# A change to a kernel

A Trainium2 kernel in Tile. Each change is traced through the code before it is run; then its result is given, and at the end why.

## The inputs

From the reference program:

~~~python
D_MODEL = 2048
BATCH = 1
SEQ = 256
DEPTH = 2
D_GROUP = D_MODEL // 2
HEAD_DIM = 128
N_MLSTM = D_GROUP // HEAD_DIM
RWKV_HEAD = 64
N_RWKV = D_GROUP // RWKV_HEAD
N_RET = D_GROUP // HEAD_DIM
N_GDN = D_GROUP // HEAD_DIM
RWKV_DECAY_RANK = max(32, int(round(1.8 * D_GROUP ** 0.5 / 32)) * 32)
RWKV_AAA_RANK = RWKV_DECAY_RANK
RWKV_GATE_RANK = max(32, int(round(0.6 * D_GROUP ** 0.8 / 32)) * 32)
CONV_WIDTH = 4
CHUNK = 64
D_FF = ((8 * D_MODEL + 767) // 768) * 256
ALPHA = (2 * DEPTH) ** 0.25
BETA = (8 * DEPTH) ** -0.25
LN_EPS = 1e-5
RWKV_LN_EPS = 64e-5
ROPE_BASE = 10000.0
RET_GAMMA_BASE = 5.0
A_SIZES = (D_GROUP, D_GROUP, D_GROUP, D_GROUP, N_MLSTM, N_MLSTM)
B_SIZES = (D_GROUP, D_GROUP, D_GROUP, RWKV_DECAY_RANK, RWKV_AAA_RANK, RWKV_GATE_RANK)
C_SIZES = (D_GROUP, D_GROUP, D_GROUP, D_GROUP)
D_SIZES = (D_GROUP, D_GROUP, D_GROUP, D_GROUP, N_GDN, N_GDN)
A_COLS = sum(A_SIZES)
B_COLS = sum(B_SIZES)
C_COLS = sum(C_SIZES)
D_COLS = sum(D_SIZES)
~~~

The reference program's inputs, by name, type and shape:

~~~text
x: float32 [1, 256, 2048]
c: float32 [1, 2048]
positions: int32 [1, 256]
ada_w: float32 [2, 2, 2048, 6144]
ada_b: float32 [2, 2, 6144]
ln_g: float32 [2, 2, 2048]
ln_b: float32 [2, 2, 2048]
ab_w_in: float32 [1, 2048, 7472]
ab_w_out: float32 [1, 2048, 2048]
mlstm_conv_w: float32 [1, 4, 2048]
mlstm_gate_b: float32 [1, 16]
mlstm_norm_g: float32 [1, 1024]
rwkv_mu: float32 [1, 3360]
rwkv_w0: float32 [1, 1024]
rwkv_w2: float32 [1, 64, 1024]
rwkv_a0: float32 [1, 1024]
rwkv_a2: float32 [1, 64, 1024]
rwkv_g2: float32 [1, 160, 1024]
rwkv_k_k: float32 [1, 1024]
rwkv_k_a: float32 [1, 1024]
rwkv_r_k: float32 [1, 1024]
rwkv_ln_g: float32 [1, 1024]
rwkv_ln_b: float32 [1, 1024]
cd_w_in: float32 [1, 2048, 8208]
cd_w_out: float32 [1, 2048, 2048]
ret_norm_g: float32 [1, 1024]
gdn_conv_w: float32 [1, 4, 3072]
gdn_a_log: float32 [1, 8]
gdn_dt_bias: float32 [1, 8]
gdn_norm_g: float32 [1, 1024]
ffn_w_gate: float32 [2, 2048, 5632]
ffn_w_up: float32 [2, 2048, 5632]
ffn_w_down: float32 [2, 5632, 2048]
~~~

## The kernel

This version passes the check below. Parts that the changes do not touch are left out, as marked.

~~~python
import math
from contextlib import ExitStack
import numpy as np
import concourse.bass as bass
from concourse import mybir
F32 = mybir.dt.float32
F32R = mybir.dt.float32r
I32 = mybir.dt.int32
AF = mybir.ActivationFunctionType
ALU = mybir.AluOpType
AX = mybir.AxisListType
PSUM = bass.MemoryType.PSUM
DRAM = bass.MemoryType.DRAM
P = 128
T = 256
NT = T // P
D = 2048
KT = D // P
KG = D // 512
# ... lines 20 to 26 left out
LEVELS = (2, 4, 8, 16, 32, 64)
COLS = {}
# ... lines 29 to 34 left out
NCOLS = _n
# ... lines 36 to 42 left out
def constants():
# ... lines 44 to 50 left out
    after = ((u > 63) & (u <= t)).astype(np.float64) - ((u <= 63) & (u > t))
    before = ((u > 63) & (u < t)).astype(np.float64) - ((u <= 63) & (u >= t))
# ... lines 53 to 58 left out
    lev = []
# ... lines 60 to 76 left out
    for cols in columns:
# ... lines 78 to 82 left out
def lay_out(x, c, positions, ada_w, ada_b, ln_g, ln_b, ab_w_in, ab_w_out, mlstm_conv_w, mlstm_gate_b, mlstm_norm_g,
# ... lines 84 to 91 left out
    cols = np.zeros((P, NCOLS), np.float32)
# ... lines 93 to 119 left out
    tiles = sum([span(4 * g, 4) + span(KT + 4 * g, 4) for g in range(KG)], []) + span(2 * KT, KT)
# ... lines 121 to 127 left out
    tiles = sum([span(b0 + 1024 * j + 128 * c, 128) for c in range(8) for j in range(3)], [])
# ... lines 129 to 143 left out
    for l in range(2):
# ... lines 145 to 147 left out
        for n in THIRDS:
            dn.append(blocks(ffn_w_down[l][512 * k0:512 * (k0 + n)], [span(512 * j, 512) for j in range(4)]))
# ... lines 150 to 156 left out
class Trunk:
    def __init__(self, tc, ins, out, stack):
        self.tc, self.nc, self.ins, self.out = tc, tc.nc, ins, out
        def pool(name, bufs, **kw):
            return stack.enter_context(tc.tile_pool(name=name, bufs=bufs, **kw))
        self.fix = pool("fix", 1)
        self.raw_p = pool("raw", 3)
        self.split_p = pool("split", 3)
        self.h_p = pool("hp", 4)
        self.a_p = pool("ap", 5)
# ... lines 167 to 192 stand in the diff
        return self.mix.tile(shape, F32, tag=tag, bufs=bufs, name=self.name("v"))
    def col(self, name, i=0, rows=P, base=0):
        o, w = COLS[name]
        return self.cols[base:base + rows, o + i:o + i + 1]
    def con(self, name, rows=P):
        o, w = CONS[name]
        return self.cons[:rows, o:o + w]
    def setup(self):
        nc, fix = self.nc, self.fix
        self.cols = fix.tile([P, NCOLS], F32, name="cols_sb")
        nc.sync.dma_start(self.cols[:], self.ins["cols"])
        self.cons = fix.tile([P, NCONS], F32, name="cons_sb")
        nc.sync.dma_start(self.cons[:], self.ins["cons"])
        self.ident = self.con("ident")
        self.sc = fix.tile([P, D], F32, name="silu_c")
        nc.sync.dma_start(self.sc[:], self.ins["crow"].to_broadcast([P, D]))
        nc.scalar.activation(self.sc[:], self.sc[:], AF.Silu)
        o = COLS["mu_r"][0]
        self.keep = fix.tile([P, 27], F32, name="one_less_mu")
        nc.vector.tensor_scalar(self.keep[:], self.cols[:, o:o + 27], -1.0, 1.0, ALU.mult, ALU.add)
        self.nkk = fix.tile([P, 16], F32, name="minus_kk")
        nc.vector.tensor_scalar(self.nkk[:, 0:8], self.cols[:, COLS["k_k"][0]:COLS["k_k"][0] + 8], -1.0, None, ALU.mult)
        nc.vector.tensor_scalar(self.nkk[:, 8:16], self.cols[:, COLS["k_a"][0]:COLS["k_a"][0] + 8], -1.0, 1.0, ALU.mult, ALU.add)
        self.rows = fix.tile([P, 32], F32, name="rows_sb")
        nc.sync.dma_start(self.rows[:], self.ins["rows"].to_broadcast([P, 32]))
# ... lines 218 to 223 stand in the diff
            if self.ada_next < 192:
                self.ada_unit(self.ada_next, deep)
                self.ada_next += 1
    def ada_unit(self, u, deep):
# ... lines 228 to 230 left out
        if deep and i % 2:
            w = self.a8([P, D])
# ... lines 233 to 237 left out
        ob = COLS["adab"][0] + 48 * sub
        if i < 32:
# ... lines 240 to 242 left out
            s = slice(4 * g, 4 * g + 4)
            sh, sc, bi = self.sh[:, s], self.ab[:, s], self.ab[:, 16 + 4 * g:20 + 4 * g]
            v.tensor_tensor(sh, m[:, i - 7:i - 3], self.cols[:, ob + i - 7:ob + i - 3], ALU.add)
            v.scalar_tensor_tensor(sc, m[:, i - 3:i + 1], 1.0, self.cols[:, ob + i - 3:ob + i + 1], ALU.add, ALU.add)
            if sub == 0:
                v.tensor_copy(bi, sh)
            else:
                og, ol = COLS["lng"][0] + 16 * (sub - 1) + 4 * g, COLS["lnb"][0] + 16 * (sub - 1) + 4 * g
                v.tensor_tensor(bi, self.cols[:, ol:ol + 4], sc, ALU.mult)
# ... lines 252 to 267 stand in the diff
        return w
    def split(self, src, n, ahead=2000):
        nc = self.nc
        with self.tc.high_priority(offset=ahead):
            w = self.raw(src)
            parts = []
            for i in range(2):
                hi = self.split_p.tile([P, 1024], F32R, tag="hi", name=self.name("hi"))
                lo = self.split_p.tile([P, 1024], F32R, tag="lo", name=self.name("lo"))
                ws = w[:, 2 * n * i:2 * n * (i + 1)]
                nc.scalar.activation(hi[:, :2 * n], ws, AF.Copy)
                nc.vector.tensor_tensor(lo[:, :2 * n], ws, hi[:, :2 * n], ALU.subtract)
                parts.append((hi, lo))
        return parts
    def unit(self, src, n, act, banks, start, stop, ahead=2000):
        parts = self.split(src, n, ahead)
        mm = self.nc.tensor.matmul
        for i in range(2):
            hi, lo = parts[i]
            for t in range(NT):
                ts = slice(P * t, P * t + P)
                for j in range(2):
                    k = 2 * i + j
                    ah, al = act[:, 0, k, ts], act[:, 1, k, ts]
                    wh, wl = hi[:, n * j:n * j + n], lo[:, n * j:n * j + n]
                    o = banks[t][:, :n]
                    first = start and k == 0
                    mm(o, ah, wh, start=first, stop=False)
# ... lines 296 to 302 stand in the diff
            self.fill(ada)
        return banks
    def fill(self, rate):
        self.ada_credit = getattr(self, "ada_credit", 0.0) + rate
        while self.ada_credit >= 0.999 and self.ada_next < self.ada_limit:
            self.ada(1)
            self.ada_credit -= 1.0
    def scaled_into(self, act, k, src, scale):
        self.nc.scalar.activation(act[:, 0, k, :], src, AF.Copy, scale=scale)
# ... lines 312 to 316 left out
    def first_h(self, g):
        nc = self.nc
        act = self.h_p.tile([P, 2, 4, T], F32R, tag="h", name=self.name("h"))
        for k2 in range(2):
            h32 = self.t2([P, 2, T])
            x = self.t2([P, 2, T])
# ... lines 323 to 334 left out
        for _ in range(3):
# ... lines 336 to 420 left out
    def ffn(self, l, x, h):
# ... lines 422 to 424 left out
        rate = 48.0 / 88 if l == 0 else 16.0 / 64
        y = [self.y8([P, D]) for _ in range(NT)]
        stats = [self.tiny([P, 24], "st", 2) for _ in range(NT)]
        j0 = d0 = 0
        for third, m in enumerate(THIRDS):
            a = []
            for j in range(j0, j0 + m):
                u0 = (l * NFB + j) * 8
                banks = self.product([gu[u0 + i] for i in range(4)], 512, h, rate)
                gs = self.q4([P, NT, 512])
                for t in range(NT):
                    nc.scalar.activation(gs[:, t, :], banks[t][:], AF.Silu)
                banks = self.product([gu[u0 + 4 + i] for i in range(4)], 512, h, rate)
                act = self.a8([P, 2, 4, T], F32R)
                for t in range(NT):
                    nc.vector.tensor_tensor(gs[:, t, :], banks[t][:], gs[:, t, :], ALU.mult)
                    b = self.bank()
                    for k in range(4):
                        nc.tensor.transpose(b[:, P * k:P * k + P], gs[:, t, P * k:P * k + P], self.ident)
                    ts = slice(P * t, P * t + P)
                    bv = b[:].rearrange("p (k t) -> p k t", k=4)
# ... lines 446 to 451 stand in the diff
                if third == 0:
                    self.first_sum(y, banks, n)
                elif third == 1:
                    self.next_sum(y, banks, n)
                    self.residual(y, x, n)
                else:
                    self.last_sum(y, banks, n, stats)
# ... lines 459 to 493 stand in the diff
                                     fill=0.0, base=0, channel_multiplier=-1)
    def unit_diagonal(self, x, n):
        self.nc.gpsimd.affine_select(x, x, pattern=[[0, n], [1, P]], compare_op=ALU.not_equal, fill=1.0, base=0, channel_multiplier=-1)
    def shifted(self, out, src, mu, rows=P):
        o = COLS[mu[0]][0] + mu[1] - COLS["mu_r"][0]
        self.nc.scalar.activation(out, src, AF.Copy, scale=self.keep[:rows, o:o + 1])
        self.nc.vector.scalar_tensor_tensor(out[:, 1:T], src[:, 0:T - 1], self.col(*mu, rows=rows), out[:, 1:T], ALU.mult, ALU.add)
    def rwkv_low(self, banks):
        nc = self.nc
        z = self.q4([P, NT, 288])
        self.g16 = self.fix.tile([P, NT, 16], F32, name="gates")
        for t in range(NT):
            nc.scalar.activation(z[:, t, :], banks[t][:, 0:288], AF.Copy)
            nc.vector.tensor_tensor(self.g16[:, t, :], banks[t][:, 288:304], self.rows[:, 0:16], ALU.add)
        lr = self.q4([P, 3, T])
        self.lr = lr
        b = [self.bank(), self.bank()]
        for t in range(NT):
            nc.tensor.transpose(b[0][:64, P * t:P * t + P], z[:, t, 0:64], self.ident)
            nc.tensor.transpose(b[0][:96, T + P * t:T + P * t + P], z[:, t, 64:160], self.ident)
            nc.tensor.transpose(b[1][:, P * t:P * t + P], z[:, t, 160:288], self.ident)
        self.shifted(lr[:64, 0, :], b[0][:64, 0:T], ("mu_w", 0), 64)
        self.shifted(lr[:96, 1, :], b[0][:96, T:2 * T], ("mu_a", 0), 96)
        self.shifted(lr[:, 2, :], b[1][:, 0:T], ("mu_g", 0))
        nc.vector.memset(lr[64:65, 0, :], 1.0)
        nc.scalar.activation(lr[:64, 0, :], lr[:64, 0, :], AF.Tanh)
# ... lines 520 to 538 stand in the diff
                self.shifted(m[:], b[:, T * j:T * j + T], (("mu_r", "mu_k", "mu_v")[what], c))
                self.rkv[c, what] = m
    def rwkv_batch(self, i):
        nc = self.nc
        w = self.q4([P, 3, T])
        s = slice(T * i, T * i + T)
# ... lines 545 to 558 stand in the diff
        ct = c % 2
# ... lines 560 to 580 stand in the diff
        rho = B["rho"][:, :, 2 * ct:2 * ct + 2]
        v.tensor_scalar(rho, b[:, T:T + 4].rearrange("p (t h) -> p t h", t=NT), 1e-24, None, ALU.max)
# ... lines 583 to 599 stand in the diff
            nc.tensor.transpose(b[:, T + P * x:T + P * x + P], bk[:, ct, x, 0, :], self.ident)
        nc.scalar.activation(B["vb"][:, 0, :, P * ct:P * ct + P], tok(b[:, 0:T]), AF.Copy)
        nc.scalar.activation(B["bkt"][:, ct], b[:, T:2 * T].rearrange("p (x s) -> p x s", x=2), AF.Copy)
    def rwkv_heads(self, B):
        nc, v = self.nc, self.nc.vector
        mm = nc.tensor.matmul
        ar, bk, rho = B["ar"], B["bk"], B["rho"]
        mk = self.a8([P, 2, 8, P])
        rbkr = self.a8([P, 8, 2, P])
        heads = [(c, h) for c in range(2) for h in range(2)]
        for t in range(NT):
            for c, h in heads:
                r = slice(64 * h, 64 * h + 64)
                j = 4 * t + 2 * c + h
                b = self.bank()
                for x in range(2):
                    mm(b[:, T * x:T * x + T], bk[r, c, x, t, :], ar[r, c, t].rearrange("p x s -> p (x s)"), start=True, stop=True)
                nc.scalar.activation(mk[:, 0, j, :], b[:, 0:P], AF.Copy, scale=rho[:, t, 2 * c + h:2 * c + h + 1])
                nc.scalar.activation(mk[:, 1, j, :], b[:, 2 * P:3 * P], AF.Copy)
                v.tensor_copy(rbkr[:, j], b[:].rearrange("p (k x s) -> p k x s", k=2, x=2)[:, :, 1, :])
            js = slice(4 * t, 4 * t + 4)
# ... lines 621 to 627 stand in the diff
        for t in range(NT):
            xb = self.bank()
            for c, h in heads:
                d = 2 * c + h
                if t and h == 0:
                    mm(xb[:, P * c:P * c + P], ar[:, c, t, 0, :], s0[:, c, :], start=True, stop=False)
                mm(xb[:, 64 * d:64 * d + 64], mk[:, 1, 4 * t + d, :], V[:, t, 64 * d:64 * d + 64], start=t == 0, stop=t == 0 or h == 1)
            x = self.t1([P, T])
            nc.scalar.activation(x[:], xb[:, 0:T], AF.Copy)
            for d in range(4):
                mm(xb[:, T + 64 * d:T + 64 * d + 64], dt[:, 4 * t + d, :], x[:, 64 * d:64 * d + 64], start=True, stop=True)
            sa = self.t1([P, 4, 64])
            v.tensor_tensor(sa[:], xb[:, T:2 * T].rearrange("p (h i) -> p h i", h=4), rho[:, t, :].unsqueeze(2).to_broadcast([P, 4, 64]), ALU.mult)
            for c, h in heads:
                d = 2 * c + h
                o = yb[:, T * t + 64 * d:T * t + 64 * d + 64]
                if t and h == 0:
                    mm(yb[:, T * t + P * c:T * t + P * c + P], ar[:, c, t, 1, :], s0[:, c, :], start=True, stop=False)
                mm(o, rbkr[:, 4 * t + d, 1, :], V[:, t, 64 * d:64 * d + 64], start=t == 0, stop=False)
                mm(o, rbkr[:, 4 * t + d, 0, :], sa[:, d, :], start=False, stop=t == 0 or h == 1)
            if t == 0:
                sb = self.bank()
                for c, h in heads:
                    r, d = slice(64 * h, 64 * h + 64), 2 * c + h
# ... lines 652 to 658 stand in the diff
                    nc.scalar.activation(s0[r, c, 64 * h:64 * h + 64], sb[r, 64 * d:64 * d + 64], AF.Copy, scale=B["scol"][r, c:c + 1])
        mv, rs = self.tiny([P, 8, 2], "mv", 2), self.tiny([P, 8])
        for j in range(8):
            st = self.tiny([P, 6])
            v.bn_stats(st[:], yb[:, 64 * j:64 * j + 64])
            v.bn_aggr(mv[:, j, :], st[:])
        va = self.tiny([P, 8])
        v.tensor_scalar(va[:], mv[:, :, 1], 64e-5, None, ALU.add)
        self.rsqrt(rs[:], va[:], [P, 8])
        v.scalar_tensor_tensor(va[:], mv[:, :, 0], -1.0, rs[:], ALU.mult, ALU.mult)
        yn = self.t2([P, NT, T])
# ... lines 670 to 673 left out
        for c in range(2):
            for t in range(NT):
                nc.tensor.transpose(b[:, T * c + P * t:T * c + P * t + P], yn[:, t, P * c:P * c + P], self.ident)
        gb = self.bank()
        for c in range(2):
            cc = 2 * B["i"] + c
            o = self.t1([P, T])
            nc.scalar.activation(o[:], b[:, T * c:T * c + T], AF.Identity, bias=self.col("rlnb", cc), scale=self.col("rlng", cc))
            v.tensor_tensor(o[:], o[:], B["vb"][:, 1, c, :], ALU.add)
            g = gb[:, T * c:T * c + T]
            mm(g, B["w"][:, 2, P * c:P * c + P], self.lr[:, 2, :], start=True, stop=False)
            mm(g, B["w"][64:96, 1, P * c:P * c + P], self.lr[64:96, 1, :], start=False, stop=True)
            v.tensor_tensor(o[:], g, o[:], ALU.mult)
            self.into(self.yT[2 + cc // 4], slice(0, T), o[:], cc % 4)
# ... lines 688 to 694 stand in the diff
            h.append(self.first_h(g))
            for p in range(4):
                self.unit(srcs[p][g], 304 if p == 0 else 512, h[g], banks[p], g == 0, g == KG - 1, 0)
        return h, banks[:1] + [self.by_tokens(b) for b in banks[1:]]
    def rwkv(self, h, rate, early):
# ... lines 700 to 735 stand in the diff
                out = outs[i + j]
                nc.scalar.activation(out, o[:] if len(out.shape) == 2 else o[:].rearrange("p (t s) -> p t s", t=NT), AF.Silu)
    def heads_out(self, src, act, gname, tile0):
        nc = self.nc
        for i in range(0, 4, 2):
            b = self.bank()
            for j in range(2):
                for t in range(NT):
                    nc.tensor.transpose(b[:, T * j + P * t:T * j + P * t + P], src[:, t, P * (i + j):P * (i + j) + P], self.ident)
            for j in range(2):
                self.scaled_into(act, i + j, b[:, T * j:T * j + T], self.col(gname, tile0 + i + j))
    def mlstm_gates(self):
        nc, v, fix = self.nc, self.nc.vector, self.fix
        f = self.g16[:, :, 8:16]
        self.lf = fix.tile([P, NT, 8], F32, name="log_f")
        sp = self.tiny([P, NT, 8])
# ... lines 752 to 755 left out
        for t in range(NT):
            nc.tensor.transpose(b[:8, P * t:P * t + P], self.g16[:, t, 0:8], self.ident)
            nc.tensor.transpose(b[:8, T + P * t:T + P * t + P], self.lf[:, t, :], self.ident)
# ... lines 759 to 769 left out
    def mlstm_weights(self, h):
        nc = self.nc
        mm = nc.tensor.matmul
# ... lines 773 to 775 left out
        L = self.t1([P, NT, P])
        for t in range(NT):
            nc.gpsimd.tensor_scalar(L[:, t, :], sl, self.lf[:, t, h:h + 1], None, ALU.mult)
        b = self.bank()
        e = self.ident[:8, h:h + 1].to_broadcast([8, P])
        mm(b[:, 0:T], L[:, 0, :], tro, start=True, stop=False)
        mm(b[:, P:T], self.lf[:, 1, h:h + 1].to_broadcast([P, P]), tr, start=False, stop=False)
        mm(b[:, 0:T], e, self.mneg[:], start=False, stop=True)
        mm(b[:, T:T + P], L[:, 1, :], tr, start=True, stop=False)
        mm(b[:, T:T + P], e, self.mneg[:, P:T], start=False, stop=True)
        E = self.t2([P, 3, P])
# ... lines 787 to 795 left out
    def mlstm_group(self, g, w, h, rate):
        nc, v = self.nc, self.nc.vector
        mm = nc.tensor.matmul
# ... lines 799 to 805 stand in the diff
        for t, b in enumerate(product(2)):
            nc.scalar.activation(so[:, t, :], b[:], AF.Sigmoid)
        va = self.q4([P, NT, 4, P + 1])
        nc.gpsimd.memset(va[:, :, :, P:P + 1], 1.0)
        for t, b in enumerate(product(3)):
            nc.scalar.activation(va[:, t, :, 0:P], b[:].rearrange("p (h d) -> p h d", h=4), AF.Copy)
        nm = self.q4([P, NT, 4, P + 1])
        st = self.tiny([P, NT, 4, 2], "mv", 2)
        for j in range(4):
            E = self.mlstm_weights(4 * g + j)
            b = self.scores(qt[:, j, :], kt[:, j, :])
# ... lines 817 to 819 left out
            mm(b[:, 0:n], E[:, 0, :], va[:, 0, j, :], start=True, stop=True)
            mm(b[:, n:2 * n], E[:, 1, :], va[:, 0, j, :], start=True, stop=False)
            mm(b[:, n:2 * n], E[:, 2, :], va[:, 1, j, :], start=False, stop=True)
            nc.scalar.activation(nm[:, :, j, :], b[:, 0:2 * n].rearrange("p (t d) -> p t d", t=NT), AF.Copy)
            for t in range(NT):
                s6 = self.tiny([P, 6])
                v.bn_stats(s6[:], nm[:, t, j, 0:P])
                v.bn_aggr(st[:, t, j, :], s6[:])
        hs = slice(4 * g, 4 * g + 4)
# ... lines 829 to 842 left out
        self.yT[g] = self.a8([P, 2, 4, T], F32R)
        self.heads_out(so, self.yT[g], "mng", 4 * g)
    def gdn_gates(self, banks):
        nc, v, fix = self.nc, self.nc.vector, self.fix
        shape = [P, NT, 8]
# ... lines 848 to 866 left out
    def gdn_group(self, g, product, rest):
        nc, v = self.nc, self.nc.vector
        mm = nc.tensor.matmul
        hs = slice(4 * g, 4 * g + 4)
# ... lines 871 to 873 left out
        vt = self.q4([P, 4, T])
        self.conv(product(), [vt[:, j, :] for j in range(4)], "gconv", 16 + 4 * g)
        b = self.bank()
        for j in range(4):
            sq = self.t2([P, NT, 2, P])
            nc.scalar.activation(sq[:], kq[:, j], AF.Square)
            for t in range(NT):
                for x in range(2):
                    o = 8 * x + 4 * t + j
                    mm(b[:, o:o + 1], sq[:, t, x, :], self.con("ones")[:, 0:1], start=True, stop=True)
        shape = [P, NT, 4]
        ss = self.tiny([P, 2, NT, 4])
        rn = self.tiny([P, 2, NT, 4], "rn", 2)
        v.tensor_scalar(ss[:], b[:, 0:16].rearrange("p (x t h) -> p x t h", x=2, t=NT), 1e-6, None, ALU.add)
        self.rsqrt(rn[:].rearrange("p x t h -> p (x t h)"), ss[:].rearrange("p x t h -> p (x t h)"), [P, 16])
        nk, wt, wn = (self.tiny(shape, n, 2) for n in ("nk", "wt", "wn"))
        v.tensor_tensor(nk[:], ss[:, 0], rn[:, 0], ALU.mult)
        v.tensor_tensor(wt[:], rn[:, 0], rn[:, 0], ALU.mult)
        v.tensor_tensor(wt[:], wt[:], self.beta[:, :, hs], ALU.mult)
        v.tensor_scalar(wn[:], wt[:], -1.0, None, ALU.mult)
        xv = self.q4([P, NT, 4, P])
        for t in range(NT):
            b = self.bank()
            for j in range(4):
                nc.tensor.transpose(b[:, P * j:P * j + P], vt[:, j, P * t:P * t + P], self.ident)
            v.tensor_tensor(xv[:, t], b[:].rearrange("p (h d) -> p h d", h=4), nk[:, t, :].unsqueeze(2).to_broadcast([P, 4, P]), ALU.mult)
        ktok = self.t2([P, 4, P])
        b = self.bank()
        for j in range(4):
            nc.tensor.transpose(b[:, P * j:P * j + P], kq[:, j, 0, 0, :], self.ident)
        nc.scalar.activation(ktok[:], b[:].rearrange("p (h d) -> p h d", h=4), AF.Copy)
        ma = self.a8([P, 2, 8, P])
        sl, tr = self.con("sl"), self.con("tr")
# ... lines 907 to 913 stand in the diff
            nc.scalar.activation(gam[:], gb[:].rearrange("p (h s) -> p h s", h=4), AF.Exp)
            for i in range(0, 4, 2):
                b = self.bank()
                for j in range(2):
                    mm(b[:, T * j:T * j + T], kq[:, i + j, t, 0, :], kq[:, i + j, t].rearrange("p x s -> p (x s)"), start=True, stop=True)
                bv = b[:].rearrange("p (j x s) -> p j x s", j=2, x=2)
                for j in range(2):
                    v.scalar_tensor_tensor(ma[:, 0, 4 * t + i + j, :], bv[:, j, 0, :], wn[:, t, i + j:i + j + 1], gam[:, i + j, :], ALU.mult, ALU.mult)
                v.tensor_tensor(ma[:, 1, 4 * t + i:4 * t + i + 2, :], bv[:, :, 1, :], gam[:, i:i + 2, :], ALU.mult)
            js = slice(4 * t, 4 * t + 4)
# ... lines 924 to 930 stand in the diff
        o = self.q4([P, NT, 4, P])
        S = None
        for t in range(NT):
            if t:
                b = self.bank()
                for j in range(4):
                    mm(b[:, P * j:P * j + P], kq[:, j, t, 0, :], S[:, j, :], start=True, stop=True)
                for j in range(4):
                    ng = self.tiny([P, 1])
                    v.tensor_scalar(ng[:], self.egc[:, 1, 4 * g + j:4 * g + j + 1], -1.0, None, ALU.mult)
                    v.scalar_tensor_tensor(xv[:, t, j, :], b[:, P * j:P * j + P], ng[:], xv[:, t, j, :], ALU.mult, ALU.add)
                b = self.bank()
                for j in range(4):
                    mm(b[:, P * j:P * j + P], kq[:, j, t, 1, :], S[:, j, :], start=True, stop=True)
                v.tensor_tensor(o[:, t], four(b), bc(self.egc[:, 1, hs]), ALU.mult)
            b = self.bank()
            for j in range(4):
                mm(b[:, P * j:P * j + P], dt[:, 4 * t + j, :], xv[:, t, j, :], start=True, stop=True)
            wv = self.t2([P, 4, P])
            v.tensor_tensor(wv[:], four(b), bc(wt[:, t, :]), ALU.mult)
            b = self.bank()
            for j in range(4):
                mm(b[:, P * j:P * j + P], ma[:, 1, 4 * t + j, :], wv[:, j, :], start=True, stop=True)
            if t:
                v.tensor_tensor(o[:, t], four(b), o[:, t], ALU.add)
            else:
                nc.scalar.activation(o[:, t], four(b), AF.Copy)
                v.tensor_tensor(wv[:], wv[:], bc(self.egc[:, 2, hs]), ALU.mult)
                b = self.bank()
                for j in range(4):
                    mm(b[:, P * j:P * j + P], ktok[:, j, :], wv[:, j, :], start=True, stop=True)
# ... lines 962 to 968 stand in the diff
        v.tensor_tensor(x[:], rn[:, 1], rn[:, 1], ALU.mult)
        v.tensor_tensor(x[:], x[:], ms[:], ALU.mult)
        v.tensor_scalar(x[:], x[:], 1.0 / (DH * DH), 1e-6, ALU.mult, ALU.add)
        self.rsqrt(s[:], x[:], shape)
# ... lines 973 to 978 left out
        self.yT[2 + g] = self.a8([P, 2, 4, T], F32R)
        self.heads_out(sz, self.yT[2 + g], "gdng", 4 * g)
    def rotations(self):
        nc, v = self.nc, self.nc.vector
        pi = self.fix.tile([P, NT], I32, name="positions")
        nc.sync.dma_start(pi[:], self.ins["pos"])
        pf = self.fix.tile([P, NT], F32, name="positions_f")
        v.tensor_copy(pf[:], pi[:])
        self.cos = self.fix.tile([P, NT, 64], F32, name="cos")
        self.sin = self.fix.tile([P, NT, 64], F32, name="sin")
        a, k = self.t1([P, NT, 64]), self.t1([P, NT, 64])
        for t in range(NT):
            v.tensor_scalar(a[:, t, :], self.con("freq"), pf[:, t:t + 1], None, ALU.mult)
        magic = 1.5 * 2.0 ** 23
        v.tensor_scalar(k[:], a[:], 1.0 / (2.0 * math.pi), magic, ALU.mult, ALU.add)
# ... lines 994 to 997 left out
        for c in (c1, c2, c3):
            v.scalar_tensor_tensor(a[:], k[:], -c, a[:], ALU.mult, ALU.add)
        v.tensor_scalar(a[:], a[:], math.pi, -math.pi, ALU.min, ALU.max)
        nc.scalar.activation(self.sin[:], a[:], AF.Sin)
        v.scalar_tensor_tensor(a[:], a[:], -1.0, a[:], ALU.mult, ALU.max)
        v.tensor_scalar(a[:], a[:], -1.0, math.pi / 2, ALU.mult, ALU.add)
# ... lines 1004 to 1029 stand in the diff
        nc, v = self.nc, self.nc.vector
        mm = nc.tensor.matmul
        qt = self.rotated(product())
        kt = self.rotated(product())
        sg = self.q4([P, NT, 512])
        for t, b in enumerate(product()):
            nc.scalar.activation(sg[:, t, :], b[:], AF.Silu)
        vv = self.q4([P, NT, 512])
        for t, b in enumerate(product()):
            nc.scalar.activation(vv[:, t, :], b[:], AF.Copy)
        o = self.q4([P, NT, 4, P])
        mv = self.tiny([P, NT, 4, 2], "mv", 2)
        for j in range(4):
            tab = self.t2([P, 384])
            nc.sync.dma_start(tab[:], self.ins["ret"][4 * g + j])
            b = self.scores(qt[:, j, :], kt[:, j, :])
            v.tensor_tensor(tab[:], b[:, 0:384], tab[:], ALU.mult)
            b = self.bank()
            d = slice(P * j, P * j + P)
            mm(b[:, 0:P], tab[:, 0:P], vv[:, 0, d], start=True, stop=True)
            mm(b[:, P:T], tab[:, P:T], vv[:, 0, d], start=True, stop=False)
            mm(b[:, P:T], tab[:, T:T + P], vv[:, 1, d], start=False, stop=True)
# ... lines 1052 to 1064 left out
        self.yT[g] = self.a8([P, 2, 4, T], F32R)
        self.heads_out(sg, self.yT[g], "retng", 4 * g)
    def mixer_ab(self, h, rate, early):
        self.yT = {}
        self.rwkv(h, rate, early)
        self.mlstm_gates()
        for g in range(2):
            self.mlstm_group(g, self.ins["w_ab"], h, rate)
    def mixer_cd(self, h, rate):
        self.yT = {}
        w = self.ins["w_z0"]
        self.gdn_gates(self.product([w[i] for i in range(KG)], 272, h, rate))
        self.rotations()
        w = self.ins["w_cd"]
        at = [0]
        def product():
            u = at[0]
            at[0] += KG
            return self.product([w[u + i] for i in range(KG)], 512, h, rate)
        def z23():
            w = self.ins["w_z1"]
            for t, b in enumerate(self.product([w[i] for i in range(KG)], 256, h, rate)):
                self.nc.scalar.activation(self.sz[0][:, t, T:2 * T], b[:, 0:T], AF.Silu)
        def z47():
            self.sz.append(self.q4([P, NT, 512]))
            for t, b in enumerate(product()):
                self.nc.scalar.activation(self.sz[1][:, t, :], b[:], AF.Silu)
        self.gdn_group(0, product, z23)
        self.gdn_group(1, product, z47)
        for g in range(2):
# ... lines 1095 to 1100 stand in the diff
            for n in range(4):
                u = 8 * half + 2 * n
                banks = self.product([w[u], w[u + 1]], 512, acts, 0.0)
                if half == 0:
                    self.first_sum(y, banks, n)
                    self.residual(y, x, n)
                else:
                    self.last_sum(y, banks, n, stats)
        return self.norm(y, stats, sub)
def body(tc, ins, out):
    with ExitStack() as stack:
        k = Trunk(tc, ins, out, stack)
        k.setup()
        k.ada_limit = 32
# ... lines 1115 to 1121 stand in the diff
        k.mixer_cd(h, 48.0 / 64)
        x, h = k.mix_out(ins["o_cd"], x, 2)
        k.ffn(1, x, h)
OUT = "y_out"
def kernel(**inputs):
# ... lines 1127 to 1131 left out
    ins = {k: nc.dram_tensor(k, a.shape, mybir.dt.from_np(a.dtype), kind="ExternalInput").ap() for k, a in arrays.items()}
    out = nc.dram_tensor(OUT, (T, D), F32, kind="ExternalOutput").ap()
# ... lines 1134 to 1136 left out
    return r.results[0][OUT].reshape(1, T, D)
~~~

## The check

Each version is built for the chip and then run in the instruction-level simulator with its race detector on. The run must end, and the outputs must be finite and agree with the reference within bounds. A version can fail by a data race, a semaphore race, a deadlock, NaN or inf, wrong values, a read of memory that it has not written, or a refusal by the build. The simulator fills memory that was never written with NaN and refuses most reads of bytes that still belong to an earlier tile. Tile gives a tile its slot at its first write; tiles of one tag take their slots in the order in which the code first writes them, while other ready work may be reordered; a deadlock over slots is found when the kernel is built.

## Change 1, to the kernel above

~~~diff
--- before.py
+++ after.py
@@ -167,26 +167,27 @@
         self.y_p = pool("yp", 3)
         self.mix = pool("mix", 1)
         self.ps_g = pool("psg", 4, space=PSUM)
-        self.ps_m = pool("psm", 4, space=PSUM)
+        self.ps_m = pool("psm", 3, space=PSUM)
+        self.ps_c = pool("psc", 1, space=PSUM)
         self.dram = pool("scratch", 1, space=DRAM)
         self.n = 0
     def name(self, s):
         self.n += 1
         return f"{s}_{self.n}"
-    def bank(self, gemm=False):
-        if gemm:
-            return self.ps_g.tile([P, 512], F32, tag="g", name=self.name("g"))
-        return self.ps_m.tile([P, 512], F32, tag="m", name=self.name("m"))
+    def bank(self, kind="m"):
+        return {"g": self.ps_g, "c": self.ps_c, "m": self.ps_m}[kind].tile([P, 512], F32, tag=kind, name=self.name(kind))
     def a8(self, shape, dt=F32):
         return self.a_p.tile(shape, dt, tag="a", name=self.name("a"))
     def y8(self, shape):
         return self.y_p.tile(shape, F32, tag="y", name=self.name("y"))
     def q4(self, shape):
-        return self.mix.tile(shape, F32, tag="q4", bufs=5, name=self.name("q"))
+        return self.mix.tile(shape, F32, tag="q4", bufs=7, name=self.name("q"))
     def t2(self, shape):
         return self.mix.tile(shape, F32, tag="t2", bufs=4, name=self.name("t"))
     def t1(self, shape):
-        return self.mix.tile(shape, F32, tag="t1", bufs=5, name=self.name("s"))
+        return self.mix.tile(shape, F32, tag="t1", bufs=4, name=self.name("s"))
+    def f1(self, shape):
+        return self.mix.tile(shape, F32, tag="f1", bufs=3, name=self.name("f"))
     def own(self, shape, tag, bufs):
         return self.mix.tile(shape, F32, tag=tag, bufs=bufs, name=self.name(tag))
     def tiny(self, shape, tag="tiny", bufs=12):
@@ -218,6 +219,7 @@
         self.sh = fix.tile([P, 32], F32, name="shift_scale")
         self.ab = fix.tile([P, 32], F32, name="affine")
         self.mod = fix.tile([P, 48], F32, name="modulation")
+        self.g1 = fix.tile([P, 16], F32, name="one_and_gate")
         self.ada_next = 0
     def ada(self, count, deep=False):
         for _ in range(count):
@@ -252,16 +254,17 @@
                 v.tensor_tensor(bi, bi, sh, ALU.add)
                 v.tensor_tensor(sc, self.cols[:, og:og + 4], sc, ALU.mult)
             return
-        if i == 32:
-            self.gate = self.y8([P, D])
         if i % 4 == 3:
-            g1 = self.tiny([P, 4])
-            v.scalar_tensor_tensor(g1[:], m[:, i - 3:i + 1], 1.0, self.cols[:, ob + i - 3:ob + i + 1], ALU.add, ALU.add)
-            b = self.bank()
+            v.scalar_tensor_tensor(self.g1[:, i - 35:i - 31], m[:, i - 3:i + 1], 1.0, self.cols[:, ob + i - 3:ob + i + 1], ALU.add, ALU.add)
+    def gate_rows(self):
+        gate = self.y8([P, D])
+        for n in range(4):
+            b = self.bank("c")
             for j in range(4):
-                nc.tensor.matmul(b[:, P * j:P * j + P], g1[:, j:j + 1].to_broadcast([P, P]), self.ident, start=True, stop=True)
-            o = P * (i - 35)
-            nc.scalar.activation(self.gate[:, o:o + 512], b[:], AF.Copy)
+                k = 4 * n + j
+                self.nc.tensor.matmul(b[:, P * j:P * j + P], self.g1[:, k:k + 1].to_broadcast([P, P]), self.ident, start=True, stop=True)
+            self.nc.scalar.activation(gate[:, 512 * n:512 * n + 512], b[:], AF.Copy)
+        return gate
     def raw(self, src):
         w = self.raw_p.tile([P, 2048], F32, tag="raw", name=self.name("raw"))
         self.nc.sync.dma_start(w[:, :src.shape[-1]], src)
@@ -296,7 +299,7 @@
                     mm(o, ah, wl, start=False, stop=False)
                     mm(o, al, wh, start=False, stop=stop and k == 3)
     def product(self, srcs, n, acts, ada=0.0):
-        banks = [self.bank(True) for _ in range(NT)]
+        banks = [self.bank("g") for _ in range(NT)]
         m = len(srcs)
         for i, s in enumerate(srcs):
             self.unit(s, n, acts[i], banks, i == 0, i == m - 1)
@@ -446,6 +449,8 @@
                     nc.scalar.activation(act[:, 0, :, ts], bv, AF.Copy)
                     nc.vector.tensor_tensor(act[:, 1, :, ts], bv, act[:, 0, :, ts], ALU.subtract)
                 a.append(act)
+            if third == 1:
+                self.gate = self.gate_rows()
             for n in range(4):
                 u0 = l * 44 + d0 + n * m
                 banks = self.product([dn[u0 + i] for i in range(m)], 512, a, 0.0)
@@ -459,35 +464,42 @@
             j0 += m
             d0 += 4 * m
         return self.norm(y, stats, sub)
-    def inverses(self, mt):
+    def inverses(self, mt, dd):
         nc, v = self.nc, self.nc.vector
-        dd = self.a8([P, 2, 8, P])
         d, dt = dd[:, 0], dd[:, 1]
-        m2 = self.con("m2").unsqueeze(1).to_broadcast([P, 4, P])
-        for i in range(2):
+        halves = [slice(0, 4), slice(4, 8)]
+        m2, m2t = (self.con(n).unsqueeze(1).to_broadcast([P, 4, P]) for n in ("m2", "m2t"))
+        four = lambda x: x.rearrange("p (h t) -> p h t", h=4)
+        for hs in halves:
             b = self.bank()
             for j in range(4):
-                nc.tensor.transpose(b[:, P * j:P * j + P], mt[:, 4 * i + j, :], self.ident)
-            v.tensor_tensor(d[:, 4 * i:4 * i + 4, :], b[:].rearrange("p (h t) -> p h t", h=4), m2, ALU.mult)
-        nc.gpsimd.tensor_tensor(dt, mt, self.con("m2t").unsqueeze(1).to_broadcast([P, 8, P]), ALU.mult)
+                nc.tensor.transpose(b[:, P * j:P * j + P], mt[:, hs.start + j, :], self.ident)
+            v.tensor_tensor(d[:, hs, :], four(b[:]), m2, ALU.mult)
+            nc.gpsimd.tensor_tensor(dt[:, hs, :], mt[:, hs, :], m2t, ALU.mult)
         lev = self.con("lev")
-        for n, b in enumerate(LEVELS):
-            dv = d.rearrange("p h (n two b) -> p h n two b", two=2, b=b)
-            pb = self.bank()
-            for j in range(8):
-                nc.tensor.matmul(pb[:, 64 * j:64 * j + 64], mt[:, j, :], dv[:, j, :, 0, :], start=True, stop=True)
-            p = self.own([P, 8, 64], "P", 1)
-            v.tensor_tensor(p[:], pb[:].rearrange("p (h s) -> p h s", h=8),
-                            lev[:, 64 * n:64 * n + 64].unsqueeze(1).to_broadcast([P, 8, 64]), ALU.mult)
-            qb = self.bank()
-            for j in range(8):
-                nc.tensor.matmul(qb[:, 64 * j:64 * j + 64], dt[:, j, :], p[:, j, :], start=True, stop=True)
-            v.tensor_tensor(dv[:, :, :, 0, :], qb[:].rearrange("p (h n b) -> p h n b", h=8, b=b), dv[:, :, :, 0, :], ALU.add)
-            for i in range(2):
-                tb = self.bank()
+        for n, size in enumerate(LEVELS):
+            dv = d.rearrange("p h (n two b) -> p h n two b", two=2, b=size)
+            mask = lev[:, 64 * n:64 * n + 64].unsqueeze(1).to_broadcast([P, 4, 64])
+            b, p = [], []
+            for hs in halves:
+                x = self.bank()
                 for j in range(4):
-                    nc.tensor.transpose(tb[:, P * j:P * j + P], d[:, 4 * i + j, :], self.ident)
-                nc.scalar.activation(dt[:, 4 * i:4 * i + 4, :], tb[:].rearrange("p (h t) -> p h t", h=4), AF.Copy)
+                    nc.tensor.matmul(x[:, 64 * j:64 * j + 64], mt[:, hs.start + j, :], dv[:, hs.start + j, :, 0, :], start=True, stop=True)
+                b.append(x)
+            for x in b:
+                p.append(self.own([P, 4, 64], "P", 2))
+                v.tensor_tensor(p[-1][:], four(x[:, 0:256]), mask, ALU.mult)
+            for hs, x, y in zip(halves, b, p):
+                for j in range(4):
+                    nc.tensor.matmul(x[:, 256 + 64 * j:320 + 64 * j], dt[:, hs.start + j, :], y[:, j, :], start=True, stop=True)
+            for hs, x in zip(halves, b):
+                o = dv[:, hs, :, 0, :]
+                v.tensor_tensor(o, x[:, 256:512].rearrange("p (h n b) -> p h n b", h=4, b=size), o, ALU.add)
+            for hs in halves:
+                x = self.bank()
+                for j in range(4):
+                    nc.tensor.transpose(x[:, P * j:P * j + P], d[:, hs.start + j, :], self.ident)
+                nc.scalar.activation(dt[:, hs, :], four(x[:]), AF.Copy)
         return dt
     def keep_upper(self, x, dims, strict):
         self.nc.gpsimd.affine_select(x, x, pattern=[[0, n] for n in dims] + [[1, P]], compare_op=ALU.is_gt if strict else ALU.is_ge,
@@ -520,19 +532,17 @@
         nc.scalar.activation(lr[64:96, 1, :], lr[64:96, 1, :], AF.Sigmoid)
         nc.scalar.activation(lr[:, 2, :], lr[:, 2, :], AF.Sigmoid)
     def by_tokens(self, banks):
-        zt = []
-        for t in range(NT):
-            z = self.own([P, 512], "zt", 6)
-            self.nc.scalar.activation(z[:], banks[t][:], AF.Copy)
-            zt.append(z)
+        zt = self.q4([P, NT, 512])
+        for t in range(NT):
+            self.nc.scalar.activation(zt[:, t, :], banks[t][:], AF.Copy)
         return zt
     def rwkv_tiles(self, zt, block):
         nc = self.nc
         for i in range(0, 4, 2):
-            b = self.bank()
+            b = self.bank("c")
             for j in range(2):
                 for t in range(NT):
-                    nc.tensor.transpose(b[:, T * j + P * t:T * j + P * t + P], zt[t][:, P * (i + j):P * (i + j) + P], self.ident)
+                    nc.tensor.transpose(b[:, T * j + P * t:T * j + P * t + P], zt[:, t, P * (i + j):P * (i + j) + P], self.ident)
             for j in range(2):
                 c, what = divmod(4 * block + i + j, 3)
                 m = self.own([P, T], "z", 4)
@@ -545,14 +555,14 @@
         nc.sync.dma_start(w[:65, 0, :], self.ins["lw"][:, s])
         nc.sync.dma_start(w[:96, 1, :], self.ins["la"][:, s])
         nc.sync.dma_start(w[:, 2, :], self.ins["lg"][:, s])
-        b = self.bank()
+        b = self.bank("c")
         for t in range(NT):
             nc.tensor.matmul(b[:, T * t:T * t + T], self.lr[:65, 0, P * t:P * t + P], w[:65, 0, :], start=True, stop=True)
-        sg = self.t2([P, NT, T])
+        sg = self.own([P, NT, T], "b2", 3)
         nc.scalar.activation(sg[:], b[:].rearrange("p (t c) -> p t c", t=NT), AF.Sigmoid)
         arbk = self.y8([P, 2, 2, 2, 256])
         return dict(i=i, w=w, sg=sg, ar=arbk[:, 0].rearrange("p c t (x s) -> p c t x s", x=2),
-                    bk=arbk[:, 1].rearrange("p c x (t s) -> p c x t s", t=2), vb=self.q4([P, 2, 2, T]), bkt=self.t2([P, 2, 2, P]),
+                    bk=arbk[:, 1].rearrange("p c x (t s) -> p c x t s", t=2), vb=self.q4([P, 2, 2, T]), bkt=self.own([P, 2, 2, P], "b2", 3),
                     rho=self.tiny([P, NT, 4], "rho", 2), scol=self.tiny([P, 2], "scol", 2))
     def rwkv_front(self, B, c):
         nc, v = self.nc, self.nc.vector
@@ -560,21 +570,21 @@
         rm, km, vm = (self.rkv.pop((c, j)) for j in range(3))
         tok = lambda x: x.rearrange("p (t s) -> p t s", t=NT)
         ar, bk, w = B["ar"], B["bk"], B["w"]
-        b = self.bank()
+        b = self.bank("c")
         for t in range(NT):
             nc.tensor.matmul(b[:, T * t:T * t + T], B["sg"][:, t, P * ct:P * ct + P], self.con("cum"), start=True, stop=True)
         gg = self.own([P, NT, 2, P], "gg", 1)
         bv = b[:].rearrange("p (t x s) -> p t x s", t=NT, x=2)
         nc.scalar.activation(gg[:], bv, AF.Exp)
-        gi = self.t1([P, NT, P])
+        gi = self.f1([P, NT, P])
         nc.scalar.activation(gi[:], bv[:, :, 0, :], AF.Exp, scale=-1.0)
         v.reciprocal(B["scol"][:, ct:ct + 1], gg[:, 1, 1, 0:1])
         v.tensor_tensor(B["scol"][:, ct:ct + 1], B["scol"][:, ct:ct + 1], gg[:, 0, 0, P - 1:P], ALU.mult)
-        b = self.bank()
+        b = self.bank("c")
         nc.tensor.matmul(b[:, 0:T], w[:64, 1, P * ct:P * ct + P], self.lr[:64, 1, :], start=True, stop=True)
-        a = self.t1([P, T])
+        a = self.f1([P, T])
         nc.scalar.activation(a[:], b[:, 0:T], AF.Sigmoid, bias=self.col("a0", c))
-        sq = self.t1([P, T])
+        sq = self.f1([P, T])
         nc.scalar.activation(sq[:], km[:], AF.Square, scale=self.col("k_k", c))
         for t in range(NT):
             nc.tensor.matmul(b[:, T + 2 * t:T + 2 * t + 2], sq[:, P * t:P * t + P], self.con("hsel"), start=True, stop=True)
@@ -583,17 +593,17 @@
         v.reciprocal(rho, rho)
         v.scalar_tensor_tensor(ar[:, ct, :, 0, :], tok(km[:]), self.nkk[:, c:c + 1], gg[:, :, 1, :], ALU.mult, ALU.mult)
         v.tensor_tensor(ar[:, ct, :, 1, :], tok(rm[:]), gg[:, :, 0, :], ALU.mult)
-        kp = self.t1([P, T])
+        kp = self.f1([P, T])
         v.tensor_scalar(kp[:], a[:], self.col("k_a", c), self.nkk[:, 8 + c:9 + c], ALU.mult, ALU.add)
         v.tensor_tensor(kp[:], kp[:], km[:], ALU.mult)
         v.tensor_tensor(bk[:, ct, 1], tok(kp[:]), gi[:], ALU.mult)
         v.scalar_tensor_tensor(a[:], km[:], self.col("k_k", c), a[:], ALU.mult, ALU.mult)
         v.tensor_tensor(bk[:, ct, 0], tok(a[:]), gi[:], ALU.mult)
         v.scalar_tensor_tensor(kp[:], rm[:], self.col("r_k", c), kp[:], ALU.mult, ALU.mult)
-        b = self.bank()
+        b = self.bank("c")
         nc.tensor.matmul(b[:, 0:T], self.con("bones"), kp[:], start=True, stop=True)
         v.tensor_tensor(B["vb"][:, 1, ct, :], b[:, 0:T], vm[:], ALU.mult)
-        b = self.bank()
+        b = self.bank("c")
         for t in range(NT):
             nc.tensor.transpose(b[:, P * t:P * t + P], vm[:, P * t:P * t + P], self.ident)
         for x in range(2):
@@ -621,7 +631,7 @@
             self.keep_upper(mk[:, :, js, :], [2, 4], True)
             self.unit_diagonal(mk[:, 0, js, :], 4)
             self.keep_upper(rbkr[:, js], [4, 2], False)
-        dt = self.inverses(mk[:, 0])
+        dt = self.inverses(mk[:, 0], self.y8([P, 2, 8, P]))
         V = B["vb"][:, 0]
         yb = self.bank()
         s0 = None
@@ -652,7 +662,7 @@
                     o = sb[:, 64 * d:64 * d + 64]
                     mm(o, B["bkt"][:, c, 1, :], V[:, 0, 64 * d:64 * d + 64], start=True, stop=False)
                     mm(o, B["bkt"][:, c, 0, :], sa[:, d, :], start=False, stop=True)
-                s0 = self.own([P, 2, P], "s0", 1)
+                s0 = self.t1([P, 2, P])
                 nc.gpsimd.memset(s0[:], 0.0)
                 for c, h in heads:
                     r, d = slice(64 * h, 64 * h + 64), 2 * c + h
@@ -688,7 +698,7 @@
     def first_products(self):
         w, low = self.ins["w_ab"], self.ins["w_low"]
         srcs = [[low[i] for i in range(KG)]] + [[w[4 * b + i] for i in range(KG)] for b in range(3)]
-        banks = [[self.bank(p < 2) for _ in range(NT)] for p in range(4)]
+        banks = [[self.bank(k) for k in kinds] for kinds in ("gg", "gg", "mm", "mc")]
         h = []
         for g in range(KG):
             self.ada(8, True)
@@ -700,36 +710,34 @@
         self.rkv = {}
         self.rwkv_low(early[0])
         w = self.ins["w_ab"]
+        tokens = early[1:]
         B = None
-        c = 0
-        for blk in range(6):
-            zt = early[1 + blk] if blk < 3 else self.by_tokens(self.product([w[4 * blk + i] for i in range(KG)], 512, h, rate))
-            self.rwkv_tiles(zt, blk)
-            while c < 8 and 3 * c + 2 < 4 * blk + 4:
-                if c % 2 == 0:
-                    B = self.rwkv_batch(c // 2)
+        c = made = 0
+        for i in range(4):
+            while len(tokens) < (3, 3, 5, 6)[i]:
+                blk = len(tokens)
+                tokens.append(self.by_tokens(self.product([w[4 * blk + k] for k in range(KG)], 512, h, rate)))
+            B = self.rwkv_batch(i)
+            for c in (2 * i, 2 * i + 1):
+                while 4 * made < 3 * c + 3:
+                    self.rwkv_tiles(tokens[made], made)
+                    made += 1
                 self.rwkv_front(B, c)
-                if c % 2:
-                    if c // 2 % 2 == 0:
-                        self.yT[2 + c // 4] = self.a8([P, 2, 4, T], F32R)
-                    self.rwkv_heads(B)
-                c += 1
+            if i % 2 == 0:
+                self.yT[2 + i // 2] = self.a8([P, 2, 4, T], F32R)
+            self.rwkv_heads(B)
     def conv(self, banks, outs, wname, tile0):
         nc, v = self.nc, self.nc.vector
-        zt = []
-        for t in range(NT):
-            z = self.own([P, 512], "zt", 6)
-            nc.scalar.activation(z[:], banks[t][:], AF.Copy)
-            zt.append(z)
+        zt = self.by_tokens(banks)
         for i in range(0, 4, 2):
-            b = self.bank()
+            b = self.bank("c")
             for j in range(2):
                 for t in range(NT):
-                    nc.tensor.transpose(b[:, T * j + P * t:T * j + P * t + P], zt[t][:, P * (i + j):P * (i + j) + P], self.ident)
+                    nc.tensor.transpose(b[:, T * j + P * t:T * j + P * t + P], zt[:, t, P * (i + j):P * (i + j) + P], self.ident)
             for j in range(2):
                 z = b[:, T * j:T * j + T]
                 c = 4 * (tile0 + i + j)
-                o = self.t1([P, T])
+                o = self.f1([P, T])
                 nc.scalar.activation(o[:], z, AF.Copy, scale=self.col(wname, c + 3))
                 for d in (1, 2, 3):
                     v.scalar_tensor_tensor(o[:, d:T], z[:, 0:T - d], self.col(wname, c + 3 - d), o[:, d:T], ALU.mult, ALU.add)
@@ -799,7 +807,8 @@
         def product(i):
             u = 4 * (6 + 4 * g + i)
             return self.product([w[u + j] for j in range(KG)], 512, h, rate)
-        qt, kt = self.q4([P, 4, T]), self.q4([P, 4, T])
+        qk = self.y8([P, 2, 4, T])
+        qt, kt = qk[:, 0], qk[:, 1]
         self.conv(product(0), [qt[:, j, :] for j in range(4)], "mconv", 4 * g)
         self.conv(product(1), [kt[:, j, :] for j in range(4)], "mconv", 8 + 4 * g)
         so = self.q4([P, NT, 512])
@@ -907,7 +916,7 @@
         for t in range(NT):
             gb = self.bank()
             for j in range(4):
-                L = self.own([P, P], "L", 2)
+                L = self.t1([P, P])
                 nc.gpsimd.tensor_scalar(L[:], sl, self.gl[:, t, 4 * g + j:4 * g + j + 1], None, ALU.mult)
                 mm(gb[:, P * j:P * j + P], L[:], tr, start=True, stop=True)
             gam = self.t2([P, 4, P])
@@ -924,7 +933,7 @@
             self.keep_upper(ma[:, 0, js, :], [4], True)
             self.unit_diagonal(ma[:, 0, js, :], 4)
             self.keep_upper(ma[:, 1, js, :], [4], False)
-        dt = self.inverses(ma[:, 0])
+        dt = self.inverses(ma[:, 0], self.a8([P, 2, 8, P]))
         rest()
         bc = lambda x: x.unsqueeze(2).to_broadcast([P, 4, P])
         four = lambda x: x[:].rearrange("p (h d) -> p h d", h=4)
@@ -962,7 +971,7 @@
                 S = self.t2([P, 4, P])
                 nc.scalar.activation(S[:], four(b), AF.Copy)
         ms, x, s = (self.tiny(shape) for _ in range(3))
-        junk = self.own([P, P], "L", 2)
+        junk = self.t1([P, P])
         for t in range(NT):
             for j in range(4):
                 nc.scalar.activation(junk[:], o[:, t, j, :], AF.Square, accum_out=ms[:, t, j:j + 1])
@@ -1004,26 +1013,25 @@
         nc.scalar.activation(self.cos[:], a[:], AF.Sin)
     def rotated(self, banks):
         nc, v = self.nc, self.nc.vector
-        rt = []
+        rt = self.q4([P, NT, 4, 2, 64])
         for t in range(NT):
             z = banks[t][:].rearrange("p (h x d) -> p h x d", h=4, x=2)
-            r = self.own([P, 4, 2, 64], "zt", 6)
+            r = rt[:, t]
             cs = self.cos[:, t, :].unsqueeze(1).to_broadcast([P, 4, 64])
             sn = self.sin[:, t, :].unsqueeze(1).to_broadcast([P, 4, 64])
-            u, w = self.t1([P, 4, 64]), self.t1([P, 4, 64])
+            u, w = self.f1([P, 4, 64]), self.f1([P, 4, 64])
             v.tensor_tensor(r[:, :, 0, :], z[:, :, 0, :], cs, ALU.mult)
             v.tensor_tensor(u[:], z[:, :, 1, :], sn, ALU.mult)
             v.tensor_tensor(r[:, :, 1, :], z[:, :, 0, :], sn, ALU.mult)
             v.tensor_tensor(w[:], z[:, :, 1, :], cs, ALU.mult)
             nc.gpsimd.tensor_tensor(r[:, :, 0, :], r[:, :, 0, :], u[:], ALU.subtract)
             nc.gpsimd.tensor_tensor(r[:, :, 1, :], r[:, :, 1, :], w[:], ALU.add)
-            rt.append(r)
         out = self.q4([P, 4, T])
         for i in range(0, 4, 2):
-            b = self.bank()
+            b = self.bank("c")
             for j in range(2):
                 for t in range(NT):
-                    nc.tensor.transpose(b[:, T * j + P * t:T * j + P * t + P], rt[t][:, i + j].rearrange("p x d -> p (x d)"), self.ident)
+                    nc.tensor.transpose(b[:, T * j + P * t:T * j + P * t + P], rt[:, t, i + j].rearrange("p x d -> p (x d)"), self.ident)
             nc.scalar.activation(out[:, i:i + 2, :], b[:].rearrange("p (j t) -> p j t", j=2), AF.Copy)
         return out
     def retention_group(self, g, product):
@@ -1095,6 +1103,7 @@
             self.retention_group(g, product)
     def mix_out(self, w, x, sub):
         y = [self.y8([P, D]) for _ in range(NT)]
+        self.gate = self.gate_rows()
         stats = [self.tiny([P, 24], "st", 2) for _ in range(NT)]
         for half in range(2):
             acts = [self.yT[2], self.yT[3]] if half == 0 else [self.yT[0], self.yT[1]]
@@ -1115,7 +1124,7 @@
         h, early = k.first_products()
         x = ins["x"]
         k.ada_limit = 80
-        k.mixer_ab(h, 48.0 / 43, early)
+        k.mixer_ab(h, 48.0 / 44, early)
         x, h = k.mix_out(ins["o_ab"], x, 0)
         x, h = k.ffn(0, x, h)
         k.ada_limit = 176
~~~

### Trace

1. The diff, hunk by hunk.
 - Pools: `psm` goes 4 to 3 and `psc` is new with 1 slot. q4 goes 5 to 7, t1 5 to 4, and f1 is new with 3.
 - `g1` in `fix`: 16 columns. `ada_unit` writes it; `gate_rows` makes a y8 tile through bank "c".
 - `product`: kind "g". `ffn`: gate at third 1.
 - `inverses`: takes `dd`, works in halves, "P" is 2 tiles of [P,4,64].
 - `by_tokens`, `conv`, `rotated`: "zt" becomes a q4 tile.
 - `rwkv_tiles`, `rwkv_batch`, `rwkv_front`, `conv`, `rotated`: bank "c". Batch tiles get tag "b2" with 3 slots.
 - `rwkv_heads`: `dd` from y8, `s0` from t1.
 - `first_products`: kinds gg, gg, mm, mc.
 - `rwkv`: new loop over batches and token blocks.
 - `mlstm_group`: q and k share one y8. GDN's `L` and `junk` move to t1. `mix_out` calls `gate_rows`. Rate is 48/44.

2. PSUM count. 4 + 3 + 1 = 8 tiles of 512 fp32, each 2 KiB. The Trainium skill's PSUM page gives 8 banks of 2 KiB per partition. It fits. `first_products` holds 4 g, 3 m and 1 c: all 8. Its `self.ada(8, True)` over 4 groups covers units 0 to 31, all on the `i < 32` branch, which returns before the gate code. The old list also held all 8. The c bank there is `banks[3][1]`, freed by `by_tokens`. `rwkv_low` then needs two m banks, freed by the same copies. Closed.

3. Space, in bytes per partition. q4 has a largest shape of [NT,4,P+1], 4128 B: +8256. t1: -1024. f1: +3072. zt: -12288. s0: -1024. L: -1024. b2: +6144. P: 2048 before and after. g1: +64. The net is +2176 B. The total cannot be formed from the printed lines, so this decides nothing.

4. `ada` and the gate. Units with rate in `mixer_ab`: RWKV blocks 3, 4 and 5 give 12, and MLSTM gives 2 × 4 × 4 = 32. The sum is 44, so 48/44 yields 48 units, 32 to 79. Gate units 32 to 47 write `self.g1[:, i - 35:i - 31]`: i = 35 gives 0:4 and i = 47 gives 12:16. All 16 columns are written before `mix_out` reads them. Closed.

5. `inverses`. For one half, columns 0:256 hold the first product and are read into `p`. The second product goes to 256:512 with `start=True`. That clears written-bits of the whole bank, not data, and nothing accumulates onto 0:256 afterwards. `p` is 2 tiles per level with 2 slots, and each is read before the next level's tile is written. Two m banks are held, and the transpose bank is a third. `yb` is a tile() call made after `inverses`. Closed.

6. The q4 order at the start of `rwkv`. Token tiles take 3 slots, `z` is the 4th, `lr` the 5th, `w` the 6th and `vb` the 7th. `z` is released by the transposes in `rwkv_low`. Seven slots suffice for batch 0.

7. The `rwkv` loop by hand. i = 0: `tokens` has 3 entries, so no product is made. `rwkv_batch(0)` uses bank "c" once, and the Sigmoid into `sg` releases it.
 c = 0: `4 * made < 3 * c + 3` is 0 < 3, so `rwkv_tiles(tokens[0], 0)` runs. `divmod(4 * block + i + j, 3)` gives (0,0), (0,1), (0,2), (1,0). These fill the tag of `m = self.own([P, T], "z", 4)`. Then 4 < 3 is false. `rwkv_front(B, 0)` pops (0,0), (0,1), (0,2) and frees their slots.
 Its own c banks: the cum bank is read by the two Exps; the second by Sigmoid and by `v.tensor_scalar(rho, ...)`; the third by the vb multiply; the fourth by the two copies. Each can be emptied before the next begins, with (1,0) idle.

8. c = 1: 4 < 6, so `rwkv_tiles(tokens[1], 1)` runs. Indices 4, 5, 6, 7 give (1,1), (1,2), (2,0), (2,1). With (1,0) that is five z tiles against four slots. Three slots came free from front(0), so (1,1), (1,2) and (2,0) take them. Can (2,1) find a slot?
 It must wait for one of (1,0), (1,1), (1,2) or (2,0) to be released. (2,0) is read only by front(2). The other three are `rm, km, vm` of front(1).

9. What does each release need?
 - `rm` is read by `v.tensor_tensor(ar[:, ct, :, 1, :], tok(rm[:]), gg[:, :, 0, :], ALU.mult)`.
 - `km` is read by the `ar[..., 0, :]` product with `gg`. Its Square alone needs no bank, but it is not the last read.
 - `vm` is read by `v.tensor_tensor(B["vb"][:, 1, ct, :], b[:, 0:T], vm[:], ALU.mult)`, and its transposes write a still later c bank.
 `gg` is `nc.scalar.activation(gg[:], bv, AF.Exp)`, and `bv` is front(1)'s first `b = self.bank("c")`. So every release needs front(1) to obtain a c bank.

10. Who holds the single c bank then? In `rwkv_tiles(…, 1)` with i = 2, `b = self.bank("c")` is filled by four transposes. Columns 0:T feed (2,0), and `self.shifted(m[:], b[:, T * j:T * j + T], …)` with j = 1 feeds (2,1). `shifted` reads `src` in an activation that writes `out`, then in a vector op. That activation is the first write of (2,1), and so is where its slot is taken. The bank cannot be released before it.
 The circle: (2,1) needs a z slot; the slot needs the last read of `rm`, `km` or `vm`; those need front(1)'s c bank; that bank needs the bank of (2,0)/(2,1) released; that release needs (2,1) written.

11. Can reordering avoid it? Front(1)'s c tile is first written after the i = 2 tile of the same tag, as one tag follows code order, and `self.ps_c = pool("psc", 1, …)` offers no second slot. Deferring the i = 2 transposes does not help, since front(1) still comes behind them. The earlier version also had five z tiles at this point, but both banks came from `psm` with 4 slots: front(1) could take another bank and free (1,0) while (2,1) waited. The change removes that escape.

12. Remaining places, briefly. `mix_out` needs y8 for two `y` and one gate: 3 slots. `rwkv_heads` uses y8 for `arbk` and `dd`, 2 of 3. `rotated` writes all of `rt[:, t]` before the gpsimd ops, which touch SBUF only. `conv` passes `zt[:, t, :]` filled for both t. No further fault is found there.

13. Weighing. The cycle of steps 8 to 11 involves only printed lines, occurs at c = 1 of batch 0, and holds on every schedule. Nothing found earlier yields wrong values, an unwritten read or a race, and the space total stays open with a growth of about 2 KiB. The forecast is a deadlock over slots, between the z tag with 4 slots and the c bank with 1, met while the kernel is built.

Verdict before the run: it deadlocks (chance of passing: 4 in 100).

### Result

The version deadlocked.

~~~text
DeadlockException: Deadlock detected!
Tile c_177_955 (needed by I-956, InstMatmult from kernel.py::575) is waiting for a slot of tag 'c' of pool 'psc' (bufs=1); all of that tag's slots are held by c_174_944.
Tile z_176_952 (needed by I-953, InstActivation from kernel.py::511) is waiting for a slot of tag 'z' of pool 'mix' (bufs=4); all of that tag's slots are held by z_161_892, z_172_938, z_173_941, z_175_949.
Tile g_537_2833 (needed by I-2845, InstMatmult from kernel.py::298) is waiting for a slot of tag 'g' of pool 'psg' (bufs=4); all of that tag's slots are held by g_369_1962, g_370_1963, g_396_2116, g_397_2117.
Tile hi_548_2878 (needed by I-2880, InstActivation from kernel.py::281) is waiting for a slot of tag 'hi' of pool 'split' (bufs=3); all of that tag's slots are held by hi_540_2837, hi_542_2841, hi_546_2874.
Tile raw_563_2984 (needed by I-2985, InstDMACopy from kernel.py::270) is waiting for a slot of tag 'raw' of pool 'raw' (bufs=3); all of that tag's slots are held by raw_545_2872, raw_551_2909, raw_558_2950.
If the tiles on a line above must be live at the same time, raise bufs= for their tag or give some of them another tag.
  line 1143, in kernel: with tile.TileContext(nc) as tc:
~~~

## Trying a fix

Steps 8 to 11 found this: `z_176` is (2,1), waiting behind `z_161`, `z_172`, `z_173` and `z_175`; its source bank `c_174` blocks `c_177`, the cum bank of front(1). The new loop must request transposes by pair, keeping each front within four z slots.

~~~diff
--- before.py
+++ after.py
@@ -537,7 +537,7 @@
             self.nc.scalar.activation(zt[:, t, :], banks[t][:], AF.Copy)
         return zt
-    def rwkv_tiles(self, zt, block):
+    def rwkv_tiles(self, zt, half):
         nc = self.nc
-        for i in range(0, 4, 2):
+        for i in (half % 2 * 2,):
             b = self.bank("c")
             for j in range(2):
@@ -545,5 +545,5 @@
                     nc.tensor.transpose(b[:, T * j + P * t:T * j + P * t + P], zt[:, t, P * (i + j):P * (i + j) + P], self.ident)
             for j in range(2):
-                c, what = divmod(4 * block + i + j, 3)
+                c, what = divmod(2 * half + j, 3)
                 m = self.own([P, T], "z", 4)
                 self.shifted(m[:], b[:, T * j:T * j + T], (("mu_r", "mu_k", "mu_v")[what], c))
@@ -720,6 +720,6 @@
             B = self.rwkv_batch(i)
             for c in (2 * i, 2 * i + 1):
-                while 4 * made < 3 * c + 3:
-                    self.rwkv_tiles(tokens[made], made)
+                while 2 * made < 3 * c + 3:
+                    self.rwkv_tiles(tokens[made // 2], made)
                     made += 1
                 self.rwkv_front(B, c)
~~~

Before fronts 0 to 3 the live z tiles become 4, 3, 4 and 3, then repeat; whole blocks would need six at c = 2. No space is added. Token tile 1 lives into batch 1, where two token tiles, `lr`, two `w` and two `vb` fill exactly seven q4 slots. Token tile 4 likewise fits in batch 3. Later slot faults and the open space total remain the risk; passing is likelier than not. Chance of passing: 77 in 100.

The patched version passed the check.

The run confirms that pairwise requests remove the slot cycle and that no later fault stops the check; the patched version was not run on a chip. The patch cures the fault for the check. It keeps the single c bank and four z slots, and gives up transposing a whole block before the next front. Token tiles 1 and 4 stay live longer. Requests by pair are not the only way to mend it: by count, six slots for the tag of `m = self.own([P, T], "z", 4)` would hold the whole blocks, if 2 KiB more per partition can be found for them.

## Why change 1 failed

Tiles of one tag take slots in code order, so the request for (2,1) deadlocks: its `z` slot can be freed only by front(1), which needs the single c bank that the source of (2,1) still holds. The trace states the order; the message gives both waits.

The earlier version made as many z tiles, but its banks came from `psm` with 4 slots, so a front could take another bank while the last z tile waited.

On a chip. The build stops while the instructions are being ordered, so no program exists and nothing reaches a chip.

The trace in hindsight. Steps 8 to 11 decided it and hold, and the message confirms the tiles. The space doubt of step 3 is settled by the second run: the patched version adds no space and passes, so the growth of 2176 B fits. That run also agrees with the clean finding of step 12 on `mix_out`, `rwkv_heads` and `rotated`, which the first result had left untested.

To carry over. When helper banks move from a shared PSUM pool to a pool with fewer slots, count for each producer how many output tiles are live at each of its writes. If the output tag is full at one of them, check whether the consumer that would free a slot needs a bank of that pool while waiting producers hold them all. Where it does, producing in smaller steps, so that the live tiles fit the tag's slots, can break the circle without more slots.
